# Reordering of the mLSTM chunk step on the tensor, vector and scalar engines, with the normaliser updates moved to another PSUM bank

A Trainium2 kernel in raw Bass, reviewed for correctness before it was run.

## The reference

~~~python
import math
import jax, jax.numpy as jnp
from jax import lax
import numpy as np
D_MODEL = 1024
BATCH = 1
SEQ = 1024
DEPTH = 1
M_HEADS = 4
M_QK_DIM = 128
M_V_DIM = 256
M_QK = M_HEADS * M_QK_DIM
M_WIDTH = M_HEADS * M_V_DIM
M_CHUNK = 64
CONV_WIDTH = 4
A_HEADS = 8
A_HEAD_DIM = 64
A_V_DIM = 2 * A_HEAD_DIM
A_QK = A_HEADS * 2 * A_HEAD_DIM
A_WIDTH = A_HEADS * A_V_DIM
Q_BLOCK = 128
ROPE_THETA = 500000.0
ROPE_DIMS = A_HEAD_DIM // 4
EPS = 1e-6
SPLIT_SIZES = (2 * M_QK, M_WIDTH, 4 * M_HEADS, M_WIDTH, M_WIDTH, A_QK, A_QK, A_WIDTH, A_WIDTH, 2 * D_MODEL)
IN_COLS = sum(SPLIT_SIZES)
kernel_name = "hybrid_mlstm_diffattn_gated_block"
def _rmsnorm(x, g):
    xf = x.astype(jnp.float32)
    y = xf * lax.rsqrt(jnp.mean(xf * xf, axis=-1, keepdims=True) + EPS)
    return (y * g.astype(jnp.float32)).astype(x.dtype)
def _rope_partial(x):
    S = x.shape[-2]
    half = ROPE_DIMS // 2
    inv = ROPE_THETA ** (-jnp.arange(0, ROPE_DIMS, 2, dtype=jnp.float32) / ROPE_DIMS)
    ang = jnp.arange(S, dtype=jnp.float32)[:, None] * inv[None, :]
    cos, sin = jnp.cos(ang), jnp.sin(ang)
    xf = x.astype(jnp.float32)
    x1, x2, rest = xf[..., :half], xf[..., half:ROPE_DIMS], xf[..., ROPE_DIMS:]
    out = jnp.concatenate([x1 * cos - x2 * sin, x2 * cos + x1 * sin, rest], axis=-1)
    return out.astype(x.dtype)
def _centred_dwconv(x, w, b):
    C = x.shape[-1]
    left = CONV_WIDTH // 2
    y = lax.conv_general_dilated(x, w[:, None, :].astype(x.dtype), window_strides=(1,),
                                 padding=[(left, CONV_WIDTH - 1 - left)],
                                 dimension_numbers=('NWC', 'WIO', 'NWC'), feature_group_count=C)
    return y + b.astype(x.dtype)
def _mlstm_chunkwise(q, k, v, i_pre, log_f):
    N, H, S, dk = q.shape
    dv = v.shape[-1]
    L = M_CHUNK
    nc = S // L
    f32 = jnp.float32
    q = q.astype(f32) * (dk ** -0.5)
    def chunk(t):
        return jnp.moveaxis(t.astype(f32).reshape(t.shape[:2] + (nc, L) + t.shape[3:]), 2, 0)
    qc, kc, vc, ic = chunk(q), chunk(k), chunk(v), chunk(i_pre)
    ac = jnp.cumsum(chunk(log_f), axis=-1)
    causal = jnp.tril(jnp.ones((L, L), dtype=bool))
    def body(carry, xs):
        C, n, m = carry
        qb, kb, vb, ib, ab = xs
        D = ab[..., :, None] - ab[..., None, :] + ib[..., None, :]
        D = jnp.where(causal, D, -jnp.inf)
        inter = ab + m[..., None]
        mj = jnp.maximum(inter, jnp.max(D, axis=-1))
        w_inter = jnp.exp(inter - mj)
        s = jnp.einsum('nhjd,nhsd->nhjs', qb, kb) * jnp.exp(D - mj[..., None])
        num = w_inter[..., None] * jnp.einsum('nhjd,nhde->nhje', qb, C) + jnp.einsum('nhjs,nhse->nhje', s, vb)
        den = w_inter * jnp.einsum('nhjd,nhd->nhj', qb, n) + jnp.sum(s, axis=-1)
        h = num / jnp.maximum(jnp.abs(den), jnp.exp(-mj))[..., None]
        A = ab[..., -1]
        g = A[..., None] - ab + ib
        m_new = jnp.maximum(A + m, jnp.max(g, axis=-1))
        wk = jnp.exp(g - m_new[..., None])
        decay = jnp.exp(A + m - m_new)
        C_new = decay[..., None, None] * C + jnp.einsum('nhs,nhsd,nhse->nhde', wk, kb, vb)
        n_new = decay[..., None] * n + jnp.einsum('nhs,nhsd->nhd', wk, kb)
        return (C_new, n_new, m_new), h
    init = (jnp.zeros((N, H, dk, dv), f32), jnp.zeros((N, H, dk), f32), jnp.zeros((N, H), f32))
    _, hs = lax.scan(body, init, (qc, kc, vc, ic, ac))
    return jnp.moveaxis(hs, 0, 2).reshape(N, H, S, dv)
def _diff_attention(q, k, v, lam):
    B, H, _, S, dh = q.shape
    nb = S // Q_BLOCK
    scale = dh ** -0.5
    qb = jnp.moveaxis(q.reshape(B, H, 2, nb, Q_BLOCK, dh), 3, 0)
    def block(qblk):
        s = jnp.einsum('bhcqd,bhckd->bhcqk', qblk, k).astype(jnp.float32) * scale
        p = jax.nn.softmax(s, axis=-1)
        a = p[:, :, 0] - lam * p[:, :, 1]
        return jnp.einsum('bhqk,bhke->bhqe', a, v.astype(jnp.float32))
    out = lax.map(block, qb)
    return jnp.moveaxis(out, 0, 2).reshape(B, H, S, 2 * dh).astype(v.dtype)
def _layer(x, layer_idx, pre_g, w_in, conv_w, conv_b, gate_b, m_norm_g, lambda_qk, a_norm_g,
           w_branch_m, w_branch_a, b_merge, w_out, post_g):
    B, S, _ = x.shape
    xn = _rmsnorm(x, pre_g)
    proj = xn @ w_in
    cuts = [int(c) for c in np.cumsum(SPLIT_SIZES)[:-1]]
    m_qk, m_v, m_g, m_o, m_z, a_q, a_k, a_v, a_z, g_merge = jnp.split(proj, cuts, axis=-1)
    m_qk = jax.nn.silu(_centred_dwconv(m_qk, conv_w, conv_b))
    mq, mk = jnp.split(m_qk, 2, axis=-1)
    mq = mq.reshape(B, S, M_HEADS, M_QK_DIM).transpose(0, 2, 1, 3)
    mk = mk.reshape(B, S, M_HEADS, M_QK_DIM).transpose(0, 2, 1, 3)
    mv = m_v.reshape(B, S, M_HEADS, M_V_DIM).transpose(0, 2, 1, 3)
    gates = (m_g.reshape(B, S, 4, M_HEADS) + gate_b).astype(jnp.float32).transpose(2, 0, 3, 1)
    i_fw, f_fw, i_bw, f_bw = gates[0], gates[1], gates[2], gates[3]
    q2 = jnp.concatenate([mq, jnp.flip(mq, 2)], axis=0)
    k2 = jnp.concatenate([mk, jnp.flip(mk, 2)], axis=0)
    v2 = jnp.concatenate([mv, jnp.flip(mv, 2)], axis=0)
    i2 = jnp.concatenate([i_fw, jnp.flip(i_bw, -1)], axis=0)
    lf2 = jax.nn.log_sigmoid(jnp.concatenate([f_fw, jnp.flip(f_bw, -1)], axis=0))
    h2 = _mlstm_chunkwise(q2, k2, v2, i2, lf2)
    h = h2[:B] + jnp.flip(h2[B:], 2)
    h = _rmsnorm(h.transpose(0, 2, 1, 3), m_norm_g.reshape(M_HEADS, M_V_DIM)).astype(x.dtype)
    h_a = jax.nn.sigmoid(m_o) * h.reshape(B, S, M_WIDTH) * jax.nn.silu(m_z)
    aq = _rope_partial(a_q.reshape(B, S, A_HEADS, 2, A_HEAD_DIM).transpose(0, 2, 3, 1, 4))
    ak = _rope_partial(a_k.reshape(B, S, A_HEADS, 2, A_HEAD_DIM).transpose(0, 2, 3, 1, 4))
    av = a_v.reshape(B, S, A_HEADS, A_V_DIM).transpose(0, 2, 1, 3)
    lam_init = 0.8 - 0.6 * math.exp(-0.3 * layer_idx)
    lq = lambda_qk.astype(jnp.float32)
    lam = jnp.exp(jnp.sum(lq[0] * lq[1])) - jnp.exp(jnp.sum(lq[2] * lq[3])) + lam_init
    o = _diff_attention(aq, ak, av, lam)
    o = _rmsnorm(o, a_norm_g).astype(jnp.float32) * (1.0 - lam_init)
    o = o.astype(x.dtype).transpose(0, 2, 1, 3).reshape(B, S, A_WIDTH)
    h_b = o * jax.nn.silu(a_z)
    g = jax.nn.sigmoid(g_merge + b_merge)
    g_a, g_b = jnp.split(g, 2, axis=-1)
    y = g_a * (h_a @ w_branch_m) + g_b * (h_b @ w_branch_a)
    out = y @ w_out
    return x + _rmsnorm(out, post_g)
def setup_inputs(seed: int = 0) -> dict:
    key = jax.random.key(seed)
    ks = jax.random.split(key, 16)
    f32 = jnp.float32
    nrm = lambda k, shp, s: (jax.random.normal(k, shp, f32) * s)
    x = nrm(ks[0], (BATCH, SEQ, D_MODEL), 1.0)
    pre_norm_g = 1.0 + nrm(ks[1], (DEPTH, D_MODEL), 0.02)
    w_in = nrm(ks[2], (DEPTH, D_MODEL, IN_COLS), D_MODEL ** -0.5)
    conv_w = nrm(ks[3], (DEPTH, CONV_WIDTH, 2 * M_QK), CONV_WIDTH ** -0.5)
    conv_b = nrm(ks[4], (DEPTH, 2 * M_QK), 0.02)
    f_base = jnp.linspace(3.0, 6.0, M_HEADS, dtype=f32)
    zero = jnp.zeros((M_HEADS,), f32)
    gate_base = jnp.stack([zero, f_base, zero, f_base])[None]
    gate_b = gate_base + nrm(ks[5], (DEPTH, 4, M_HEADS), 0.1)
    m_norm_g = 1.0 + nrm(ks[6], (DEPTH, M_WIDTH), 0.02)
    lambda_qk = nrm(ks[7], (DEPTH, 4, A_HEAD_DIM), 0.1)
    a_norm_g = 1.0 + nrm(ks[8], (DEPTH, A_V_DIM), 0.02)
    w_branch_m = nrm(ks[9], (DEPTH, M_WIDTH, D_MODEL), M_WIDTH ** -0.5)
    w_branch_a = nrm(ks[10], (DEPTH, A_WIDTH, D_MODEL), A_WIDTH ** -0.5)
    b_merge = nrm(ks[11], (DEPTH, 2 * D_MODEL), 0.02)
    w_out = nrm(ks[12], (DEPTH, D_MODEL, D_MODEL), D_MODEL ** -0.5)
    post_norm_g = 1.0 + nrm(ks[13], (DEPTH, D_MODEL), 0.02)
    return {"x": x, "pre_norm_g": pre_norm_g, "w_in": w_in, "conv_w": conv_w, "conv_b": conv_b,
            "gate_b": gate_b, "m_norm_g": m_norm_g, "lambda_qk": lambda_qk, "a_norm_g": a_norm_g,
            "w_branch_m": w_branch_m, "w_branch_a": w_branch_a, "b_merge": b_merge, "w_out": w_out,
            "post_norm_g": post_norm_g}
def reference(x, pre_norm_g, w_in, conv_w, conv_b, gate_b, m_norm_g, lambda_qk, a_norm_g,
              w_branch_m, w_branch_a, b_merge, w_out, post_norm_g):
    for l in range(DEPTH):
        x = _layer(x, l, pre_norm_g[l], w_in[l], conv_w[l], conv_b[l], gate_b[l], m_norm_g[l],
                   lambda_qk[l], a_norm_g[l], w_branch_m[l], w_branch_a[l], b_merge[l], w_out[l],
                   post_norm_g[l])
    return x
_drawn_inputs = setup_inputs
def setup_inputs(seed=0):
    import zlib
    import numpy as np
    out = dict(_drawn_inputs(seed))
    spreads = {}
    factors = {'conv_b': 7.969, 'm_norm_g': 7.125, 'a_norm_g': 4.69, 'b_merge': 8.0, 'post_norm_g': 3.88}
    for name, (base, spread) in spreads.items():
        noise = np.random.default_rng([zlib.crc32(name.encode()), seed]).standard_normal(out[name].shape)
        drawn = base * np.exp(spread * noise) if base else spread * noise
        out[name] = __import__('jax').numpy.asarray(drawn.astype(out[name].dtype))
    for name, factor in factors.items():
        out[name] = (out[name] * factor).astype(out[name].dtype)
    return out
~~~

## The kernel before

This version passed the check below.

Parts that the change does not touch are left out, as marked.

~~~python
import math
from contextlib import ExitStack
import numpy as np
import concourse.bass as bass
from concourse import mybir
P = 128
D = 1024
S = 1024
KT = D // P
ST = S // P
HALF = 512
MH, MQK, MV = 4, 128, 256
NC = S // P
AH, AD, AV = 8, 64, 128
CONV = 4
THETA, ROPE = 500000.0, AD // 4
EPS = 1e-6
LAM_INIT = 0.8 - 0.6 * math.exp(-0.3 * 0)
MASKED = -1e30
LARGEST = 80.0
SPLITS = (2 * MH * MQK, MH * MV, 4 * MH, MH * MV, MH * MV, 2 * AH * AD, 2 * AH * AD, AH * AV, AH * AV, 2 * D)
C_MQK, C_MV, C_MG, C_MO, C_MZ, C_AQ, C_AK, C_AV, C_AZ, C_GM, IN_COLS = (
    int(c) for c in np.cumsum((0,) + SPLITS))
G_M = 8
G_A = G_M + 8 * MH
G_GL = G_A + 4 * (AH - 1)
G_G = G_GL + 4
G_FA = G_G + 8
G_FB = G_FA + KT
G_O = G_FB + KT
G_END = G_O + KT
F32 = mybir.dt.float32
F32R = mybir.dt.float32r
ALU = mybir.AluOpType
ACT = mybir.ActivationFunctionType
AX_X = mybir.AxisListType.X
PASSES = ((0, 0), (0, 1), (1, 0))
QUARTER = 2 * P
QUARTERS = D // QUARTER
AHEAD = 6
SPLIT_K = 2
K_ID, K_REV, K_MASK, K_COS, K_SIN = 0, P, 2 * P, 4 * P, 4 * P + S
K_END = 4 * P + 2 * S
Q_B, Q_WINTER, Q_EMJ, Q_WK = range(4)
Q_ALL = 4
ROWS = 32 + MH
V_CW, V_CB, V_MG = 0, CONV * 2 * MH, (CONV + 1) * 2 * MH
V_BM, V_AG, V_ROWS = V_MG + KT, V_MG + 3 * KT, V_MG + 3 * KT + 1
PREP_DVE = ("wg_zero", "wg_hi", "wg_lo", "vecs", "conv0", "again", "bmerge", "pick",
# ... lines 50 to 52 left out
PREP_ACT = ("lam_exp", "exp_f", "ln_f", "decay", "w_inter", "emj", "w_k")
N_SMALL = 13
# ... lines 55 to 64 left out
V_ROUND = (0, 3)
# ... lines 66 to 70 left out
def hybrid_block(nc, x, pre_norm_g, w_in, conv_w, conv_b, gate_b, m_norm_g, lambda_qk, a_norm_g,
                 w_branch_m, w_branch_a, b_merge, w_out, post_norm_g, consts, out):
    ctx = ExitStack()
    with ctx:
        def sb(name, shape, dt=F32, at=ctx):
            return at.enter_context(nc.sbuf_tensor(name, shape, dt))
        def sem(name):
            return ctx.enter_context(nc.semaphore(name))
        def signal(name, per_head=1, base=0):
            return Signal(sem(name), per_head, base)
        spill_m = nc.dram_tensor("spill_m", [KT, P, S], F32, kind="Internal").ap()
        spill_a = nc.dram_tensor("spill_a", [KT, P, S], F32, kind="Internal").ap()
        m_rows = nc.dram_tensor("m_rows", [2, MH, S], F32, kind="Internal").ap()
        spill_g = nc.dram_tensor("spill_g", [2 * KT, P, S], F32, kind="Internal").ap()
# ... lines 85 to 201 left out
        ps = ctx.enter_context(nc.psum_tensor("ps", [P, 8, HALF], F32))
# ... lines 203 to 307 left out
        def _(sp):
# ... lines 309 to 334 left out
            for dst, src in small:
                sp.dma_start(dst, src, allow_slow_non_contiguous=True).then_inc(small_loaded, 16)
            assert len(small) == N_SMALL
            load_weights(0, 0, 0, 0, w_in_v, C_MQK)
# ... lines 339 to 550 left out
        def _(pe):
            def proj_half(base, per_head, h, j, half, moving=xs, amid=None, amid_at=KT // 2, begin=0, end=KT):
# ... lines 553 to 564 left out
                if end == KT:
                    mm.then_inc(proj_done, 1)
            def product(dst, st, mv, start=True, stop=True):
                for n, (a, b) in enumerate(PASSES):
                    mm = pe.matmul(dst, st(a), mv(b), start=(start and n == 0), stop=(stop and n == 2))
# ... lines 570 to 589 left out
            for half in range(2):
                mm = pe.matmul(ps[:, 6 + half, :], ones[0:1, :], pre_row[:, half * HALF:(half + 1) * HALF],
                               start=True, stop=True)
            mm.then_inc(gain_done, 1)
            for t in range(ST // 2):
# ... lines 595 to 616 left out
            for m in range(MH):
                for r in range(2):
                    at = 256 + 2 * NC * m + NC * r
                    mm = pe.matmul(ps[:, 7, at:at + NC], pick[:, r, m, :], r_dec[:], start=True, stop=True)
            mm.then_inc(prep_pe, 1)
            pe.wait_ge(prep_act, prep_act_at("w_k"))
# ... lines 623 to 630 left out
            pe.matmul(ps[:, 7, 0:NC * Q_ALL * MH], rev[:], colrev[:].rearrange("p c q m -> p (c q m)"),
                      start=True, stop=True).then_inc(prep_pe, 1)
            def tr_round(h, k, srcs, first=False):
                bank = (7, 2)[k % 2]
# ... lines 635 to 638 left out
                mm.then_inc(tr_done.sem, 1)
            def k_rounds(h):
                pe.wait_ge(conv_dve.sem, conv_dve.after(h + 1, 11))
                for i in range(2):
                    tr_round(h, 6 + i, [qkf[:, 1, c * P:(c + 1) * P] for c in range(4 * i, 4 * i + 4)])
            def v_rounds(h, e, first=False):
                g, _ = tile_no(G_M, 8, h, 6 + e)
                pe.wait_ge(proj_read, 2 * g + 2)
                for i in range(2):
                    tr_round(h, 4 + 4 * e + i, [vz[:, e, c * P:(c + 1) * P] for c in range(4 * i, 4 * i + 4)], first)
            def chunk(r, t):
                return t if r == 0 else NC - 1 - t
            def m_scores(h, t):
                if t == 0:
                    pe.wait_ge(qk_lo.sem, qk_lo.after(h, 1))
                    pe.wait_ge(tr_read.sem, tr_read.after(h - 1, 9))
                else:
                    pe.wait_ge(score_kept.sem, score_kept.after(h, t - 1))
                for r in range(2):
                    c = chunk(r, t)
                    sl = slice(c * P, (c + 1) * P)
                    mm = product(ps[:, 2, r * P:(r + 1) * P], lambda a: kT[:, a, sl], lambda b: qT[:, b, sl])
                mm.then_inc(score_done.sem, 1)
            def n_updates(h):
                pe.wait_ge(hcols.sem, hcols.after(h, 0))
                for c in range(NC):
                    at = MV + 4 + 2 * c
                    pe.matmul(ps[:, 7, at:at + 2], kseq[:, c], hc[:, c:16 - c:15 - 2 * c, Q_WK], start=True, stop=True)
            def m_products(h, t):
                if t > 0:
                    pe.wait_ge(clo_done.sem, clo_done.after(h, t - 1))
                    pe.wait_ge(num_done.sem, num_done.after(h, t - 1))
                    for r in range(2):
                        c = chunk(r, t)
                        sl = slice(c * P, (c + 1) * P)
                        mm = product(ps[:, (5, 3)[r], 0:MV + 2], lambda a: qT[:, a, sl], lambda b: cs[:, b, r, :])
                    mm.then_inc(inter_done.sem, 1)
                pe.wait_ge(ptlo_done.sem, ptlo_done.after(h, t))
                for r in range(2):
                    c = chunk(r, t)
                    mm = product(ps[:, (4, 7)[r], 0:MV + 2], lambda a: pt[:, a, r, :], lambda b: vS[:, b, c, :])
                mm.then_inc(intra_done.sem, 1)
                if t < NC - 1:
                    pe.wait_ge(kwlo_done.sem, kwlo_done.after(h, t))
                    if t > 0:
                        pe.wait_ge(state_done.sem, state_done.after(h, t - 1))
                    for r in range(2):
                        c = chunk(r, t)
                        mm = product(ps[:, 6, r * MV:(r + 1) * MV], lambda a: kw[:, a, r, :],
                                     lambda b: vS[:, b, c, 0:MV])
                    mm.then_inc(upd_done.sem, 1)
            def h_rounds(h, e):
                for i in range(2):
                    tr_round(h, 2 * e + i, [hacc[:, c, e * P:(e + 1) * P] for c in range(4 * i, 4 * i + 4)],
                             first=(e == 0))
            def m_head(h, last):
                proj_half(G_M, 8, h, 0, 0, amid=lambda: v_rounds(h - 1, 1))
                m_scores(h, 0)
                n_updates(h)
                for t in range(NC):
                    proj_half(G_M, 8, h, (t + 1) // 2, (t + 1) % 2)
                    m_products(h, t)
                    if t + 1 < NC // 2:
                        m_scores(h, t + 1)
                proj_half(G_M, 8, h, 4, 1)
                proj_half(G_M, 8, h, 5, 0)
                pe.wait_ge(num_done.sem, num_done.after(h, NC - 1))
                pe.wait_ge(hs_done.sem, hs_done.after(h))
                h_rounds(h, 0)
                proj_half(G_M, 8, h, 5, 1)
                h_rounds(h, 1)
                for half in range(2):
                    proj_half(G_M, 8, h, 6, half)
                proj_half(G_M, 8, h, 7, 0, amid=None if last else lambda: v_rounds(h, 0), amid_at=5)
                proj_half(G_M, 8, h, 7, 1, amid=None if last else lambda: k_rounds(h), amid_at=7)
            pe.wait_ge(prep_dve, prep_dve_at("col_bw"))
            proj_half(0, 0, 0, 7, 0, amid=lambda: v_rounds(-1, 0, first=True))
            proj_half(0, 0, 0, 7, 1, amid=lambda: k_rounds(-1))
            with pe.Fori(0, MH - 1) as h:
                m_head(h, False)
            m_head(MH - 1, True)
            def a_scores(h, q):
                if q == 0:
# ... lines 722 to 743 left out
            def pv(h, n):
# ... lines 745 to 749 left out
                for k in range(KT):
                    mm = product(ps[:, 7, 0:2 * P], lambda a: va[:, a, k, :], lambda b: at_s[:, b, k, :],
                                 start=(k == 0), stop=(k == KT - 1))
                mm.then_inc(a_pv.sem, 1)
            def squares(h, n):
                pe.wait_ge(a_osq.sem, a_osq.after(h, n))
                pe.matmul(ps[:, 7, 2 * P:4 * P], ones[:], osq[:], start=True, stop=True).then_inc(a_ss.sem, 1)
            def a_head(h, first, last):
                def filler(n, amid=None, begin=0, end=KT):
# ... lines 759 to 772 left out
                for q in range(ST):
# ... lines 774 to 781 left out
                    if q < 5:
                        filler(q + 1, amid=(lambda: v_round(1)) if q == 0 else None)
                    elif q == 5:
                        filler(6, end=4)
# ... lines 786 to 790 left out
                    if q % 2 == 1:
                        pv(h, q // 2)
            a_head(0, True, False)
            with pe.Fori(1, AH - 1) as h:
                a_head(h, False, False)
# ... lines 796 to 833 left out
        def _(dve):
# ... lines 835 to 844 left out
            def x_low(t):
                for i in range(2):
                    dve.wait_ge(x_hi, 2 * t + i + 1)
                    dst = slice(4 * i, 4 * i + 4), slice(t * P, (t + 1) * P)
                    dve.tensor_tensor(xs[:, 1, dst[0], dst[1]],
                                      ps[:, 2 + 2 * (t % 2) + i, :].rearrange("p (k s) -> p k s", k=4),
                                      xs[:, 0, dst[0], dst[1]].bitcast(F32), ALU.subtract).then_inc(x_lo, 1)
            def wg_cols(part):
                return wgs[:, part].rearrange("p k (kind r x) -> p k r kind x", kind=2, r=2)[:, :, :, :, 0:MH]
# ... lines 854 to 926 left out
            def qk_low(hn, j):
                dve.wait_ge(qk_hi.sem, qk_hi.after(hn, j))
                dve.tensor_tensor((qT, kT)[j][:, 1], qkf[:, j], (qT, kT)[j][:, 0].bitcast(F32),
                                  ALU.subtract).then_inc(qk_lo.sem, 1)
            def v_low(hn, e):
                for i in range(2):
                    dve.wait_ge(tr_hi.sem, tr_hi.after(hn, 2 * e + i))
                    dve.tensor_tensor(vS[:, 1, 4 * i:4 * i + 4, e * P:(e + 1) * P],
                                      ps[:, (7, 2)[i], :].rearrange("p (c d) -> p c d", c=4),
                                      vS[:, 0, 4 * i:4 * i + 4, e * P:(e + 1) * P].bitcast(F32),
                                      ALU.subtract).then_inc(tr_read.sem, 1)
            dve.wait_ge(rows_set, 7)
            gate_rows(r_i, 0, ("i_fw", "i_bw"))
# ... lines 940 to 942 left out
            dve.wait_ge(prep_act, prep_act_at("ln_f"))
            mark(dve.scalar_tensor_tensor(r_f[:], r_f[:], 0.0, r_t[:], ALU.min, ALU.subtract), "log_f")
            after_step("log_f")
            mark(dve.tensor_tensor_scan(r_t[:], r_reset[:], r_f[:], 0.0, ALU.mult, ALU.add), "a")
            after_step("a")
            mark(dve.tensor_tensor(r_i[:], r_i[:], r_t[:], ALU.subtract), "b")
            mark(dve.tensor_copy(chunks(r_carry)[:, 1:NC, 0], chunks(r_t)[:, 0:NC - 1, P - 1]), "carry")
            after_step("carry")
# ... lines 951 to 954 left out
            after_step("m_prev")
            mark(dve.tensor_tensor(r_dec[:], r_mp[:], m_end, ALU.subtract), "decay")
            wide = [ROWS, NC, P]
            mark(dve.tensor_tensor(chunks(r_winter), r_mp[:].unsqueeze(2).to_broadcast(wide), chunks(r_m),
                                   ALU.subtract), "w_inter")
            mark(dve.tensor_tensor(r_t[:], r_t[:], r_m[:], ALU.add), "a_plus_m")
            mark(dve.tensor_tensor(chunks(r_wk), chunks(r_i), m_end.unsqueeze(2).to_broadcast(wide),
                                   ALU.subtract), "w_k")
            mark(dve.tensor_copy(r_reset[32:32 + MH], r_m[32:32 + MH, ::-1]), "m_rev")
            conv_taps(0, 0)
# ... lines 965 to 968 left out
            mark(dve.scalar_tensor_tensor(neglam[:], lams[:, 3:4], -LAM_INIT, lams[:, 2:3], ALU.add,
                                          ALU.subtract), "neglam")
            conv_final(0, 0)
            dve.wait_ge(prep_pe, 4)
# ... lines 973 to 981 left out
            ones_cols = ones[:, 0:2 * NC].rearrange("p (c two) -> p c two", two=2)
            dve.tensor_copy(vS[:, 0, :, MV:MV + 2], ones_cols)
            dve.tensor_scalar(vS[:, 1, :, MV:MV + 2], ones_cols, 0.0, None, ALU.mult)
            conv_final(0, 1)
            qk_low(0, 0)
            qk_low(0, 1)
            v_low(0, 1)
            def gate_clamp(h, e, part):
                g, _ = tile_no(G_M, 8, h, 2 * e + part)
                dve.wait_ge(proj_read, 2 * g + 2)
                src = rawb[:] if part == 0 else zg[:, e]
                if part == 0 and e == 1:
                    dve.wait_ge(gate_dve.sem, gate_dve.after(h, 2))
                dve.tensor_scalar(ab[:, part], src, -1.0, LARGEST, ALU.mult, ALU.min).then_inc(gate_dve.sem, 1)
            def gate_sum(h, e):
                dve.wait_ge(gate_act.sem, gate_act.after(h, 5 * e + 3))
                dve.tensor_tensor(ab[:, 1], ab[:, 0], ab[:, 1], ALU.add).then_inc(gate_dve.sem, 1)
            def gate_final(h, e):
                dve.wait_ge(gate_act.sem, gate_act.after(h, 5 * e + 4))
                dve.scalar_tensor_tensor(zg[:, e], zg[:, e], hg[:, e:e + 1], ab[:, 1], ALU.mult,
                                         ALU.mult).then_inc(gate_dve.sem, 1)
            def chunk(r, t):
                return t if r == 0 else NC - 1 - t
            def m_step(h, t):
                dve.wait_ge(w_done.sem, w_done.after(h, t))
                if t < NC // 2:
                    dve.wait_ge(score_done.sem, score_done.after(h, t))
                    scores = ps[:, 2, 0:2 * P].rearrange("p (r j) -> p r j", r=2)
                else:
                    dve.wait_ge(score_kept.sem, score_kept.after(h, NC - 1 - t))
                    scores = sc[:, NC - 1 - t, ::-1]
                dve.tensor_tensor(wt[:], scores, wt[:], ALU.mult).then_inc(ptf_done.sem, 1)
                dve.wait_ge(pthi_done.sem, pthi_done.after(h, t))
                dve.tensor_tensor(pt[:, 1], wt[:], pt[:, 0].bitcast(F32), ALU.subtract).then_inc(ptlo_done.sem, 1)
                if t < NC - 1:
                    dve.wait_ge(kwhi_done.sem, kwhi_done.after(h, t))
                    for r in range(2):
                        lo = dve.scalar_tensor_tensor(kw[:, 1, r], kseq[:, chunk(r, t)], hc[:, 8 * r + t, Q_WK:Q_WK + 1],
                                                      kw[:, 0, r].bitcast(F32), ALU.mult, ALU.subtract)
                    lo.then_inc(kwlo_done.sem, 1)
                if t == 1:
                    clear_pads()
                if t == 2:
                    gate_clamp(h, 0, 0)
                elif t == 4:
                    gate_clamp(h, 0, 1)
                elif t == 5:
                    gate_sum(h, 0)
                elif t == 6:
                    gate_final(h, 0)
                    gate_clamp(h, 1, 0)
                if t > 0:
                    dve.wait_ge(intersc_done.sem, intersc_done.after(h, t - 1))
                def add_intra(r):
                    src = ps[:, (4, 7)[r], 0:MV + 2]
                    if t > 0:
                        return dve.tensor_tensor(num[:, r], src, num[:, r], ALU.add)
                    return dve.tensor_copy(num[:, r], src)
                dve.wait_ge(intra_done.sem, intra_done.after(h, t))
                add_intra(0)
                if t < NC - 1:
                    dve.wait_ge(upd_done.sem, upd_done.after(h, t))
                    upd = ps[:, 6, :].rearrange("p (r e) -> p r e", r=2)
                    def nup(r):
                        at = MV + 4 + 2 * chunk(r, t) + r
                        return ps[:, 7, at:at + 1].to_broadcast([P, 2])
                    if t == 0:
                        dve.tensor_copy(cf[:, :, 0:MV], upd)
                        for r in range(2):
                            d = dve.tensor_copy(cf[:, r, MV:MV + 2], nup(r))
                    else:
                        dve.wait_ge(clo_done.sem, clo_done.after(h, t - 1))
                        for r in range(2):
                            dve.scalar_tensor_tensor(cf[:, r, 0:MV], cf[:, r, 0:MV], hd[:, 8 * r + t:8 * r + t + 1],
                                                     upd[:, r], ALU.mult, ALU.add)
                            d = dve.scalar_tensor_tensor(cf[:, r, MV:MV + 2], cf[:, r, MV:MV + 2],
                                                         hd[:, 8 * r + t:8 * r + t + 1], nup(r), ALU.mult, ALU.add)
                    d.then_inc(state_done.sem, 1)
                add_intra(1).then_inc(num_done.sem, 1)
                dve.wait_ge(num_done.sem, num_done.after(h, t))
                dve.tensor_scalar(dsm[:, 0], num[:, :, MV], -1.0, None, ALU.mult).then_inc(den_chain.sem, 1)
                dve.wait_ge(den_chain.sem, den_chain.after(h, 3 * t))
                for r in range(2):
                    d = dve.scalar_tensor_tensor(dsm[:, 1, r:r + 1], num[:, r, MV:MV + 1],
                                                 hc[:, 8 * r + t, Q_EMJ:Q_EMJ + 1], dsm[:, 0, r:r + 1],
                                                 ALU.max, ALU.max)
                d.then_inc(den_chain.sem, 1)
                dve.wait_ge(den_chain.sem, den_chain.after(h, 3 * t + 1))
                dve.reciprocal(dsm[:, 2], dsm[:, 1]).then_inc(den_chain.sem, 1)
                if t < NC - 1:
                    dve.wait_ge(chi_done.sem, chi_done.after(h, t))
                    dve.tensor_tensor(cs[:, 1], cf[:], cs[:, 0].bitcast(F32), ALU.subtract).then_inc(clo_done.sem, 1)
                dve.wait_ge(den_chain.sem, den_chain.after(h, 3 * t + 2))
                if t > 0:
                    dve.wait_ge(h_done.sem, h_done.after(h, t - 1))
                for r in range(2):
                    c = chunk(r, t)
                    if t < NC // 2:
                        d = dve.tensor_scalar(hacc[:, c], num[:, r, 0:MV], dsm[:, 2, r:r + 1], None, ALU.mult)
                    else:
                        d = dve.scalar_tensor_tensor(hacc[:, c], num[:, r, 0:MV], dsm[:, 2, r:r + 1], hacc[:, c],
                                                     ALU.mult, ALU.add)
                d.then_inc(h_done.sem, 1)
            def h_out(h, e):
                for k in (2 * e, 2 * e + 1):
                    i = k % 2
# ... lines 1088 to 1110 left out
            def k_low(hh, comps=(0, 1)):
                for c in comps:
                    dve.wait_ge(a_qk_hi.sem, a_qk_hi.after(hh, c))
                    dve.tensor_tensor(ks[own[c], c, 1], qkf[own[c], 1], ks[own[c], c, 0].bitcast(F32),
                                      ALU.subtract).then_inc(a_qk_lo.sem, 1)
            def q_low(hh, c):
                dve.wait_ge(a_qk_hi.sem, a_qk_hi.after(hh, 2 + c))
                dve.tensor_tensor(qs[own[1 - c], c], qkf[own[c], 0], qs[own[c], c].bitcast(F32),
                                  ALU.subtract).then_inc(a_qk_lo.sem, 1)
            def m_head(h, last):
                dve.tensor_copy(hc[:], col[:, :, :, bass.ds(h, 1)].rearrange("p c q one -> p c (q one)")) \
                    .then_inc(hcols.sem, 1)
                dve.tensor_copy(hd[:], decay[:, bass.ds(h, 1), :].rearrange("p one c -> p (one c)")).then_inc(hcols.sem, 1)
# ... lines 1124 to 1156 left out
            with dve.Fori(0, MH - 1) as h:
                m_head(h, False)
            m_head(MH - 1, True)
            def mix(h, q):
                b = q % 2
# ... lines 1162 to 1171 left out
            def maxima(h, q):
                for c in range(2):
                    dve.wait_ge(a_score.sem, a_score.after(h, 2 * q + c))
                    dve.tensor_reduce(nmax[:, q % 2, c:c + 1], ps[:, 2 + 2 * c:4 + 2 * c, :].rearrange("p b k -> p (b k)"),
                                      AX_X, ALU.max, negate=True).then_inc(a_max.sem, 1)
            def a_low_round(h, k, dst):
                dve.wait_ge(a_tr_hi.sem, a_tr_hi.after(h, k))
                dve.tensor_tensor(dst(1), ps[:, 6, :].rearrange("p (k s) -> p k s", k=4), dst(0).bitcast(F32),
                                  ALU.subtract).then_inc(a_tr_read.sem, 1)
            def v_dst(i):
                return lambda p: va[:, p, 4 * i:4 * i + 4, :]
# ... lines 1183 to 1235 left out
            def h_low(n, k):
                h = (hT, xs)[n]
                dve.wait_ge(h_hi, KT * n + k + 1)
                dve.tensor_tensor(h[:, 1, k], h[:, 1, k].bitcast(F32), h[:, 0, k].bitcast(F32),
                                  ALU.subtract).then_inc(h_lo, 1)
            for k in range(KT):
                h_low(0, k)
            def merge(n, base):
                def pair(c):
                    for par in range(2):
# ... lines 1246 to 1258 left out
                        else:
# ... lines 1260 to 1263 left out
                            dve.tensor_tensor(ys[:, 1, bass.ds(2 * c + par, 1), :].rearrange("p one s -> p (one s)"), yd,
                                              ys[:, 0, bass.ds(2 * c + par, 1), :].rearrange(
                                                  "p one s -> p (one s)").bitcast(F32),
                                              ALU.subtract).then_inc(y_lo, 1)
                if n == 0:
                    for c in range(KT // 2):
# ... lines 1270 to 1307 left out
        def _(act):
# ... lines 1309 to 1311 left out
            def split_high(base, per_head, h, j):
                _, b = tile_no(base, per_head, h, j)
                act.wait_ge(raw_loaded[b], 16 * ((per_head // 2) * h + ((base + j) // 2 + 1)))
                act.activation(wsp[b][:, 0], raw[b][:], ACT.Copy).then_inc(w_high, 1)
            def read_half(base, per_head, h, j, half, dst, scale=1.0, bias=None):
                g, _ = tile_no(base, per_head, h, j)
                act.wait_ge(proj_done, 2 * g + half + 1)
                if bias is None:
                    act.activation(dst, ps[:, half, :], ACT.Copy, scale=scale).then_inc(proj_read, 1)
                else:
                    act.activation(dst, ps[:, half, :], ACT.Identity, bias=bias).then_inc(proj_read, 1)
# ... lines 1323 to 1332 left out
            def x_high(t):
                for i in range(2):
                    act.wait_ge(x_tr, 2 * t + i + 1)
                    act.activation(xs[:, 0, 4 * i:4 * i + 4, t * P:(t + 1) * P],
                                   ps[:, 2 + 2 * (t % 2) + i, :].rearrange("p (k s) -> p k s", k=4),
                                   ACT.Copy).then_inc(x_hi, 1)
            act.wait_ge(consts_set, 1)
            for t in range(ST):
# ... lines 1341 to 1357 left out
            def qk_high(hn, j):
                act.wait_ge(conv_dve.sem, conv_dve.after(hn, 10 + j))
                act.activation((qT, kT)[j][:, 0], qkf[:, j], ACT.Copy).then_inc(qk_hi.sem, 1)
            def read_conv_half(base, per_head, h, j, tile, half):
                at = CONV // 2 + half * HALF
                read_half(base, per_head, h, tile, half, conv_in[j][:, at:at + HALF])
            def k_rows(h):
                for i in range(2):
                    act.wait_ge(tr_done.sem, tr_done.after(h, 6 + i))
                    act.activation(kseq[:, 4 * i:4 * i + 4], ps[:, (7, 2)[i], :].rearrange("p (c d) -> p c d", c=4),
                                   ACT.Copy).then_inc(tr_read.sem, 1)
            def v_high(h, e):
                for i in range(2):
                    act.wait_ge(tr_done.sem, tr_done.after(h, 4 + 4 * e + i))
                    act.activation(vS[:, 0, 4 * i:4 * i + 4, e * P:(e + 1) * P],
                                   ps[:, (7, 2)[i], :].rearrange("p (c d) -> p c d", c=4),
                                   ACT.Copy).then_inc(tr_hi.sem, 1)
            def read_gate(base, per_head, h, j, half, n, buf, bias):
                if half == 0 and not (isinstance(n, int) and n < 2):
# ... lines 1377 to 1423 left out
            v_high(-1, 1)
            def chunk(r, t):
                return t if r == 0 else NC - 1 - t
            def gate_exp_ln(h, e, part):
                act.wait_ge(gate_dve.sem, gate_dve.after(h, 4 * e + part))
                exp_ln(ab[:, part], gate_act.sem, gate_act.after(h, 5 * e + 2 * part))
            def gate_exp(h, e):
                act.wait_ge(gate_dve.sem, gate_dve.after(h, 4 * e + 2))
                act.activation(ab[:, 1], ab[:, 1], ACT.Exp, scale=-1.0).then_inc(gate_act.sem, 1)
            def read_oz(h, n):
                j, half = divmod(n, 2)
                cols = slice(half * HALF, (half + 1) * HALF)
                if n == 4:
                    act.wait_ge(gate_dve.sem, gate_dve.after(h, 0))
                read_half(G_M, 8, h, j, half, rawb[:, cols] if j % 2 == 0 else zg[:, j // 2, cols])
            def read_qk(h, j, half, last):
                if not last:
                    read_conv_half(G_M, 8, h, j, 4 + j, half)
                else:
                    read_rope(G_M, 8, h, 0, 2 * j, half)
            def m_step(h, t, last):
                if t == 0:
                    act.wait_ge(hcols.sem, hcols.after(h, 0))
                    act.wait_ge(w_arg_set, h + 1)
                else:
                    act.wait_ge(ptlo_done.sem, ptlo_done.after(h, t - 1))
                for r in range(2):
                    c = chunk(r, t)
                    a = act.activation(wt[:, r], w_arg[:, r, c * P:(c + 1) * P], ACT.Exp,
                                       bias=hc[:, 8 * r + t, Q_B:Q_B + 1])
                a.then_inc(w_done.sem, 1)
                act.wait_ge(ptf_done.sem, ptf_done.after(h, t))
                if t > 0:
                    act.wait_ge(intra_done.sem, intra_done.after(h, t - 1))
                act.activation(pt[:, 0], wt[:], ACT.Copy).then_inc(pthi_done.sem, 1)
                if t < NC // 2:
                    act.activation(sc[:, t], ps[:, 2, 0:2 * P].rearrange("p (r j) -> p r j", r=2),
                                   ACT.Copy).then_inc(score_kept.sem, 1)
                if t < NC - 1:
                    if t > 0:
                        act.wait_ge(upd_done.sem, upd_done.after(h, t - 1))
                    else:
                        act.wait_ge(tr_read.sem, tr_read.after(h - 1, 7))
                    for r in range(2):
                        a = act.activation(kw[:, 0, r], kseq[:, chunk(r, t)], ACT.Copy,
                                           scale=hc[:, 8 * r + t, Q_WK:Q_WK + 1])
                    a.then_inc(kwhi_done.sem, 1)
                if t == 3:
                    gate_exp_ln(h, 0, 0)
                elif t == 5:
                    gate_exp_ln(h, 0, 1)
                elif t == 6:
                    gate_exp(h, 0)
                elif t == 7:
                    gate_exp_ln(h, 1, 0)
                if t < NC - 1:
                    read_oz(h, t + 1)
                else:
                    read_qk(h, 0, 0, last)
                if t > 0:
                    act.wait_ge(inter_done.sem, inter_done.after(h, t - 1))
                    act.wait_ge(h_done.sem, h_done.after(h, t - 1))
                    for r in range(2):
                        a = act.activation(num[:, r], ps[:, (5, 3)[r], 0:MV + 2], ACT.Copy,
                                           scale=hc[:, 8 * r + t, Q_WINTER:Q_WINTER + 1])
                    a.then_inc(intersc_done.sem, 1)
                if t < NC - 1:
                    act.wait_ge(state_done.sem, state_done.after(h, t))
                    act.activation(cs[:, 0], cf[:], ACT.Copy).then_inc(chi_done.sem, 1)
            own = (slice(0, AD), slice(AD, P))
            def k_high(hh):
                if is_zero(hh):
                    act.wait_ge(rope_k0, 3)
                else:
                    act.wait_ge(rope_done, 3 * (4 * hh + 3) + 3)
                for c in range(2):
                    act.activation(ks[own[c], c, 0], qkf[own[c], 1], ACT.Copy).then_inc(a_qk_hi.sem, 1)
            def q_high(hh, comps=(0, 1)):
                for c in comps:
                    act.activation(qs[own[c], c], qkf[own[c], 0], ACT.Copy).then_inc(a_qk_hi.sem, 1)
            def read_rope(base, per_head, h, hh, n, half):
                if half == 0 and not is_zero(hh):
# ... lines 1506 to 1508 left out
            def m_head(h, last):
# ... lines 1510 to 1514 left out
                act.wait_ge(h_done.sem, h_done.after(h, NC - 1))
                junk = kseq[:].rearrange("p c d -> p (c d)").bitcast(mybir.dt.bfloat16)
                for c in range(NC):
                    a = act.activation(junk[:, c * MV:(c + 1) * MV], hacc[:, c], ACT.Square,
# ... lines 1519 to 1558 left out
            with act.Fori(0, MH - 1) as h:
                m_head(h, False)
            m_head(MH - 1, True)
            def exps(h, q, comps=(0, 1)):
                b = q % 2
# ... lines 1564 to 1569 left out
            def high_round(h, k, dst):
                act.wait_ge(a_tr.sem, a_tr.after(h, k))
                act.activation(dst, ps[:, 6, :].rearrange("p (k s) -> p k s", k=4), ACT.Copy).then_inc(a_tr_hi.sem, 1)
            def at_dst(q, i):
                return at_s[:, 0, 4 * i:4 * i + 4, (q % 2) * P:(q % 2 + 1) * P]
            def o_read(h, n):
                act.wait_ge(a_pv.sem, a_pv.after(h, n))
                if n > 0:
                    act.wait_ge(a_ost.sem, a_ost.after(h, 2 * (n - 1)))
                act.activation(of[:], ps[:, 7, 0:2 * P], ACT.Copy).then_inc(a_of.sem, 1)
            def o_rstd(h, n):
                act.wait_ge(a_ss.sem, a_ss.after(h, n))
# ... lines 1582 to 1644 left out
            def h_high(n, k):
                h = (hT, xs)[n]
                act.wait_ge(h_loaded[k], 16 * (n + 1))
                act.activation(h[:, 0, k], h[:, 1, k].bitcast(F32), ACT.Copy).then_inc(h_hi, 1)
            for c in range(4):
                for j in range(2):
                    act.activation(fbias[:, j:j + 1], bmerge[:, 8 + j + 2 * c:9 + j + 2 * c], ACT.Copy).then_inc(bias_set, 1)
                    act.wait_ge(bias_set, 2 * c + (j + 1))
                    for half in range(2):
                        read_gate(G_G, 2, c, j, half, 8 + j + 2 * c, qkf, fbias[:, j:j + 1])
                    h_high(0, 2 * c + j)
            def merge_pair(n, base, c):
                for par in range(2):
# ... lines 1658 to 1669 left out
                    if n == 1:
                        act.wait_ge(f_y, 2 * c + par + 1)
                        act.sem_inc(step_begun, 1)
                        act.activation(ys[:, 0, bass.ds(2 * c + par, 1), :].rearrange("p one s -> p (one s)"),
                                       ya[:, bass.ds(2 * c + par, 1), :].rearrange("p one s -> p (one s)"),
                                       ACT.Copy).then_inc(y_hi, 1)
            def merge(n, base):
                if n == 0:
# ... lines 1678 to 1706 left out
_INS = ["x", "pre_norm_g", "w_in", "conv_w", "conv_b", "gate_b", "m_norm_g", "lambda_qk", "a_norm_g",
# ... lines 1708 to 1725 left out
def kernel(**inputs):
# ... lines 1727 to 1731 left out
    args = [nc.dram_tensor(n, a.shape, mybir.dt.from_np(a.dtype), kind="ExternalInput").ap()
            for n, a in arrays.items()]
    out = nc.dram_tensor("out", (1, S, D), F32, kind="ExternalOutput").ap()
# ... lines 1735 to 1738 left out
~~~

## The change

The change shortens the recurrent chain of the mLSTM chunk loop. Each step now does the state update (scaled keys, `upd`, `cf`) before the intra-chunk product, so that `state_done` no longer waits for `intersc_done` or `intra_done`. The normaliser products of `n_updates` move from PSUM bank 7 to bank 3, because the vector engine now reads them while the tensor engine may be writing the intra product into bank 7.

~~~diff
--- before.py
+++ after.py
@@ -662,9 +662,9 @@
             def n_updates(h):
                 pe.wait_ge(hcols.sem, hcols.after(h, 0))
                 for c in range(NC):
                     at = MV + 4 + 2 * c
-                    pe.matmul(ps[:, 7, at:at + 2], kseq[:, c], hc[:, c:16 - c:15 - 2 * c, Q_WK], start=True, stop=True)
+                    pe.matmul(ps[:, 3, at:at + 2], kseq[:, c], hc[:, c:16 - c:15 - 2 * c, Q_WK], start=True, stop=True)
             def m_products(h, t):
                 if t > 0:
                     pe.wait_ge(clo_done.sem, clo_done.after(h, t - 1))
                     pe.wait_ge(num_done.sem, num_done.after(h, t - 1))
@@ -672,13 +672,8 @@
                         c = chunk(r, t)
                         sl = slice(c * P, (c + 1) * P)
                         mm = product(ps[:, (5, 3)[r], 0:MV + 2], lambda a: qT[:, a, sl], lambda b: cs[:, b, r, :])
                     mm.then_inc(inter_done.sem, 1)
-                pe.wait_ge(ptlo_done.sem, ptlo_done.after(h, t))
-                for r in range(2):
-                    c = chunk(r, t)
-                    mm = product(ps[:, (4, 7)[r], 0:MV + 2], lambda a: pt[:, a, r, :], lambda b: vS[:, b, c, :])
-                mm.then_inc(intra_done.sem, 1)
                 if t < NC - 1:
                     pe.wait_ge(kwlo_done.sem, kwlo_done.after(h, t))
                     if t > 0:
                         pe.wait_ge(state_done.sem, state_done.after(h, t - 1))
@@ -686,8 +681,13 @@
                         c = chunk(r, t)
                         mm = product(ps[:, 6, r * MV:(r + 1) * MV], lambda a: kw[:, a, r, :],
                                      lambda b: vS[:, b, c, 0:MV])
                     mm.then_inc(upd_done.sem, 1)
+                pe.wait_ge(ptlo_done.sem, ptlo_done.after(h, t))
+                for r in range(2):
+                    c = chunk(r, t)
+                    mm = product(ps[:, (4, 7)[r], 0:MV + 2], lambda a: pt[:, a, r, :], lambda b: vS[:, b, c, :])
+                mm.then_inc(intra_done.sem, 1)
             def h_rounds(h, e):
                 for i in range(2):
                     tr_round(h, 2 * e + i, [hacc[:, c, e * P:(e + 1) * P] for c in range(4 * i, 4 * i + 4)],
                              first=(e == 0))
@@ -1010,16 +1010,16 @@
                 else:
                     dve.wait_ge(score_kept.sem, score_kept.after(h, NC - 1 - t))
                     scores = sc[:, NC - 1 - t, ::-1]
                 dve.tensor_tensor(wt[:], scores, wt[:], ALU.mult).then_inc(ptf_done.sem, 1)
-                dve.wait_ge(pthi_done.sem, pthi_done.after(h, t))
-                dve.tensor_tensor(pt[:, 1], wt[:], pt[:, 0].bitcast(F32), ALU.subtract).then_inc(ptlo_done.sem, 1)
                 if t < NC - 1:
                     dve.wait_ge(kwhi_done.sem, kwhi_done.after(h, t))
                     for r in range(2):
                         lo = dve.scalar_tensor_tensor(kw[:, 1, r], kseq[:, chunk(r, t)], hc[:, 8 * r + t, Q_WK:Q_WK + 1],
                                                       kw[:, 0, r].bitcast(F32), ALU.mult, ALU.subtract)
                     lo.then_inc(kwlo_done.sem, 1)
+                dve.wait_ge(pthi_done.sem, pthi_done.after(h, t))
+                dve.tensor_tensor(pt[:, 1], wt[:], pt[:, 0].bitcast(F32), ALU.subtract).then_inc(ptlo_done.sem, 1)
                 if t == 1:
                     clear_pads()
                 if t == 2:
                     gate_clamp(h, 0, 0)
@@ -1029,23 +1029,19 @@
                     gate_sum(h, 0)
                 elif t == 6:
                     gate_final(h, 0)
                     gate_clamp(h, 1, 0)
-                if t > 0:
-                    dve.wait_ge(intersc_done.sem, intersc_done.after(h, t - 1))
                 def add_intra(r):
                     src = ps[:, (4, 7)[r], 0:MV + 2]
                     if t > 0:
                         return dve.tensor_tensor(num[:, r], src, num[:, r], ALU.add)
                     return dve.tensor_copy(num[:, r], src)
-                dve.wait_ge(intra_done.sem, intra_done.after(h, t))
-                add_intra(0)
                 if t < NC - 1:
                     dve.wait_ge(upd_done.sem, upd_done.after(h, t))
                     upd = ps[:, 6, :].rearrange("p (r e) -> p r e", r=2)
                     def nup(r):
                         at = MV + 4 + 2 * chunk(r, t) + r
-                        return ps[:, 7, at:at + 1].to_broadcast([P, 2])
+                        return ps[:, 3, at:at + 1].to_broadcast([P, 2])
                     if t == 0:
                         dve.tensor_copy(cf[:, :, 0:MV], upd)
                         for r in range(2):
                             d = dve.tensor_copy(cf[:, r, MV:MV + 2], nup(r))
@@ -1056,8 +1052,12 @@
                                                      upd[:, r], ALU.mult, ALU.add)
                             d = dve.scalar_tensor_tensor(cf[:, r, MV:MV + 2], cf[:, r, MV:MV + 2],
                                                          hd[:, 8 * r + t:8 * r + t + 1], nup(r), ALU.mult, ALU.add)
                     d.then_inc(state_done.sem, 1)
+                if t > 0:
+                    dve.wait_ge(intersc_done.sem, intersc_done.after(h, t - 1))
+                dve.wait_ge(intra_done.sem, intra_done.after(h, t))
+                add_intra(0)
                 add_intra(1).then_inc(num_done.sem, 1)
                 dve.wait_ge(num_done.sem, num_done.after(h, t))
                 dve.tensor_scalar(dsm[:, 0], num[:, :, MV], -1.0, None, ALU.mult).then_inc(den_chain.sem, 1)
                 dve.wait_ge(den_chain.sem, den_chain.after(h, 3 * t))
@@ -1451,15 +1451,8 @@
                     c = chunk(r, t)
                     a = act.activation(wt[:, r], w_arg[:, r, c * P:(c + 1) * P], ACT.Exp,
                                        bias=hc[:, 8 * r + t, Q_B:Q_B + 1])
                 a.then_inc(w_done.sem, 1)
-                act.wait_ge(ptf_done.sem, ptf_done.after(h, t))
-                if t > 0:
-                    act.wait_ge(intra_done.sem, intra_done.after(h, t - 1))
-                act.activation(pt[:, 0], wt[:], ACT.Copy).then_inc(pthi_done.sem, 1)
-                if t < NC // 2:
-                    act.activation(sc[:, t], ps[:, 2, 0:2 * P].rearrange("p (r j) -> p r j", r=2),
-                                   ACT.Copy).then_inc(score_kept.sem, 1)
                 if t < NC - 1:
                     if t > 0:
                         act.wait_ge(upd_done.sem, upd_done.after(h, t - 1))
                     else:
@@ -1467,8 +1460,15 @@
                     for r in range(2):
                         a = act.activation(kw[:, 0, r], kseq[:, chunk(r, t)], ACT.Copy,
                                            scale=hc[:, 8 * r + t, Q_WK:Q_WK + 1])
                     a.then_inc(kwhi_done.sem, 1)
+                act.wait_ge(ptf_done.sem, ptf_done.after(h, t))
+                if t > 0:
+                    act.wait_ge(intra_done.sem, intra_done.after(h, t - 1))
+                act.activation(pt[:, 0], wt[:], ACT.Copy).then_inc(pthi_done.sem, 1)
+                if t < NC // 2:
+                    act.activation(sc[:, t], ps[:, 2, 0:2 * P].rearrange("p (r j) -> p r j", r=2),
+                                   ACT.Copy).then_inc(score_kept.sem, 1)
                 if t == 3:
                     gate_exp_ln(h, 0, 0)
                 elif t == 5:
                     gate_exp_ln(h, 0, 1)
~~~

## The check

The check is the build for the chip, then a run in the instruction-level simulator with its race detector on. The run must end, and the outputs must be finite and agree with the reference within bounds. The ways it can end:

A. it passes
B. a data race: two accesses to the same memory (SBUF, PSUM or DRAM) that nothing orders, a PSUM bank conflict among them
C. a semaphore race: a wait that different increments can meet, or an increment or clear that is not ordered with a wait and can change what the wait sees
D. deadlock or hang: instructions wait on each other for ever, whether the build finds the cycle, the simulator stops, or the run times out
E. NaN or inf turns up in an output or on the way
F. wrong values: finite, but they differ from the reference by more than the check allows
G. a read of memory that was never written or still holds another tile's data, or an access out of bounds
H. the build refuses the kernel: no space, an operand or instruction that the hardware rules do not allow, or a check of the builder such as low-precision accumulation
I. the chip stops the program with an error

## The review, before the run

**Bank 3 (least trusted).**
- It now holds the inter product for r=1 in columns 0..257 and the normaliser columns 260..275, from `at = MV + 4 + 2 * c` with c ≤ 7. The columns are disjoint and fit the 512 of a bank. A later `start=True` clears written bits but not data, as it did in bank 7.
- PE write against DVE read: `nup` at t is read after `upd_done` t. PE issues inter t before upd t, so inter t has finished. Inter t+1 waits `num_done.after(h, t - 1)` in its own numbering, and DVE increments that after the `nup` reads. Ordered.
- PE write against ACT read: ACT's read leads to `intersc_done`, then DVE's `num_done`, then the next inter product. Ordered.
- Head change: PE passes `num_done.after(h, NC - 1)` before the next head's `n_updates`. For head 0, the x transposes in bank 3 are read before PE passes its wait for `x_lo` at `2 * ST`, and PE has also waited for `col_bw`.
- ACT read against DVE read: for t = 1..6, ACT reads `ps[:, (5, 3)[r], 0:MV + 2]` after `inter_done`, and DVE reads `ps[:, 3, at:at + 1]` after `upd_done`. The `intersc_done` wait now comes after the `nup` reads, so nothing orders the two. They share no element and neither writes, so no value can change under a byte or read/write rule. The Trainium skill's PSUM page says two reading engines on one bank and quadrant also collide on silicon. A detector with that rule would report this pair.

**Banks 4, 6, 7, 2.**
- Intra t writes banks 4 and 7 after `ptlo_done` t, which follows DVE's step t-1 `add_intra` reads in program order.
- Bank 6 is rewritten only after `state_done` t-1.
- Scores in bank 2 still wait for `score_kept`, and ACT's copy follows `ptf_done`.
- Leaving `nup` in bank 7 would now have raced with intra, so the move was needed.

**SBUF buffers.**
- `kw`: ACT writes it after `upd_done` t-1. At t=0 the previous head's upd 6 is covered by ACT's earlier wait on `state_done` 6. DVE's low part follows `kwhi_done`.
- `wt`: ACT rewrites it after `ptlo_done` t-1, and DVE's `wt` reads precede that increment.
- `pt`: ACT rewrites it after `intra_done` t-1.
- `cf`: rewritten after `clo_done` t-1, which follows `chi_done`, so ACT has read it.
- `num`: ACT writes after `h_done` t-1, and DVE adds after `intersc_done` and `intra_done`. Both waits still precede `add_intra(0)`.
- `vS`: upd 0 no longer waits for `ptlo_done`, but `m_scores` at t=0 waits `tr_read.after(h - 1, 9)`, and `kwlo_done` follows `v_low` on DVE.

**Deadlock, one step.**
- ACT: `w_done`, then `kwhi` (needs upd t-1), then `pthi` (needs ptf t and intra t-1).
- DVE: ptf, kwlo, ptlo, upd wait, state, intersc and intra waits, num.
- PE: inter (needs clo and num t-1), upd (needs kwlo), intra (needs ptlo).
- No edge points back within a step. ACT raises `intersc_done` before it waits `state_done`, and `state_done` no longer needs intersc.
- At t=7 the kw and upd blocks are skipped on all three engines.
- Gates: `gate_sum` at t=5 needs ACT's t=5 `gate_exp_ln`, which follows pthi 5 and needs only DVE's t=4 clamp. At t=6, `gate_final` needs `gate_exp`, whose input was signalled at t=5. Both still resolve.

**Counts.** No increment was added or removed. Per head, `upd_done`, `state_done`, `kwlo_done` and `kwhi_done` get 7; `intra_done`, `ptlo_done` and `num_done` get 8; `inter_done` and `intersc_done` get 7. ACT's `tr_read` wait at t=0 has the same value and still stands directly before the `kw` write.

**Numerics and rules.** The arithmetic and operands are the same. The `cf` update still has one PSUM tensor input. `nup` is written in every head before its first read.

The one open point is the unordered ACT/DVE read pair in bank 3. A race normally needs a write, so a pass is somewhat more likely than a report.

A 0.56, B 0.35, C 0.01, D 0.03, E 0.01, F 0.02, G 0.01, H 0.01, I 0.00

Forecast: A

## The result

The version failed with a data race.

~~~text
PsumBankConflict: PSUM bank conflict (core 0): DVE READ(ps) and the earlier Activation READ(ps) both use PSUM bank 3, partitions 0-31, and nothing orders them: the earlier instruction is Activation instruction #108 and engine DVE is only synchronized with Activation instructions through #104. Two engines may not access one 2048-byte PSUM bank within the same 32-partition quadrant at the same time, reads included and whether or not their bytes overlap (here partitions 0-127 on Activation and 0-127 on DVE): the bank is one single-ported RAM per partition and the hardware does not arbitrate. On trn2 the NEFF runs to completion and NRT reports TRAINIUM_NC_ERROR_TYPE_PSUM_COLLISION (NRT_EXEC_COMPLETED_WITH_ERR, code 1004), a colliding read can return corrupted data and a colliding Activation or DVE write is mostly dropped; measured for every pairing of a PE write, an Activation read or write and a DVE read or write in one block, clean across quadrants and across banks. Order the two with a semaphore wait, or put them on different banks. (neuron-cc's scheduler fences such pairs, in a pass concourse does not run; Tile serializes the accesses to each PSUM bank.)
Prior Instruction I-8143 : ACT Activation out=[dt.float32@num_set+258:[[516, 128], [1, 258]]] in=[dt.float32@ps_set+1536:[[4096, 128], [1, 258]], 0, dt.float32@head_cols_set+37:[[64, 128], [1, 1]], 0] func=ActivationFunctionType.Copy  update:S[intersc_done]++1
Current Instruction I-6130 : DVE TensorScalarPtr out=[dt.float32@state_f32_set+256:[[516, 128], [1, 2]]] in=[dt.float32@state_f32_set+256:[[516, 128], [1, 2]], dt.float32@head_decay_set+1:[[16, 128], [1, 1]], dt.float32@ps_set+1798:[[4096, 128], [0, 2]]] op0=AluOpType.mult reverse0=False op1=AluOpType.add reverse1=False apply_transpose=False is_tensor_scalar_addr=False is_scalar_tensor_tensor=True is_tensor_tensor_scan=False negate_second_output=False 
~~~

## The repair

A later version passed the same check. Against the failing version:

~~~diff
--- before.py
+++ after.py
@@ -1024,18 +1024,20 @@
                 if t == 2:
                     gate_clamp(h, 0, 0)
                 elif t == 4:
                     gate_clamp(h, 0, 1)
                 elif t == 5:
                     gate_sum(h, 0)
                 elif t == 6:
                     gate_final(h, 0)
                     gate_clamp(h, 1, 0)
+                if t > 0:
+                    dve.wait_ge(intersc_done.sem, intersc_done.after(h, t - 1))
                 def add_intra(r):
                     src = ps[:, (4, 7)[r], 0:MV + 2]
                     if t > 0:
                         return dve.tensor_tensor(num[:, r], src, num[:, r], ALU.add)
                     return dve.tensor_copy(num[:, r], src)
                 if t < NC - 1:
                     dve.wait_ge(upd_done.sem, upd_done.after(h, t))
                     upd = ps[:, 6, :].rearrange("p (r e) -> p r e", r=2)
                     def nup(r):
@@ -1047,20 +1049,18 @@
                             d = dve.tensor_copy(cf[:, r, MV:MV + 2], nup(r))
                     else:
                         dve.wait_ge(clo_done.sem, clo_done.after(h, t - 1))
                         for r in range(2):
                             dve.scalar_tensor_tensor(cf[:, r, 0:MV], cf[:, r, 0:MV], hd[:, 8 * r + t:8 * r + t + 1],
                                                      upd[:, r], ALU.mult, ALU.add)
                             d = dve.scalar_tensor_tensor(cf[:, r, MV:MV + 2], cf[:, r, MV:MV + 2],
                                                          hd[:, 8 * r + t:8 * r + t + 1], nup(r), ALU.mult, ALU.add)
                     d.then_inc(state_done.sem, 1)
-                if t > 0:
-                    dve.wait_ge(intersc_done.sem, intersc_done.after(h, t - 1))
                 dve.wait_ge(intra_done.sem, intra_done.after(h, t))
                 add_intra(0)
                 add_intra(1).then_inc(num_done.sem, 1)
                 dve.wait_ge(num_done.sem, num_done.after(h, t))
                 dve.tensor_scalar(dsm[:, 0], num[:, :, MV], -1.0, None, ALU.mult).then_inc(den_chain.sem, 1)
                 dve.wait_ge(den_chain.sem, den_chain.after(h, 3 * t))
                 for r in range(2):
                     d = dve.scalar_tensor_tensor(dsm[:, 1, r:r + 1], num[:, r, MV:MV + 1],
                                                  hc[:, 8 * r + t, Q_EMJ:Q_EMJ + 1], dsm[:, 0, r:r + 1],
~~~

## Which parts matter

Each of these was run through the same check:

- only the part of the repair at lines 1033 to 1033 (from `def add_intra(r):`) of the failing version: passed the check
- only the part of the repair at lines 1056 to 1057 (from `if t > 0:`) of the failing version: failed with a data race, as before

## Why

The fault is a pair of reads of PSUM bank 3 by two engines with nothing to order them. Two edits of the change make it together.

The first edit moves the normaliser columns. `n_updates` now writes `ps[:, 3, at:at + 2]`, and `nup` returns `ps[:, 3, at:at + 1].to_broadcast([P, 2])`. Bank 3 also holds the inter product for r=1, which the scalar engine reads as `ps[:, (5, 3)[r], 0:MV + 2]`.

The second edit moves `dve.wait_ge(intersc_done.sem, intersc_done.after(h, t - 1))` below the `cf` update. Before the change it stood above the `nup` reads.

The tool's operands give the place.
- On the scalar engine, `ps_set+1536` is 3 × 512, the start of bank 3. `head_cols_set+37` is 9 × 4 + 1, so 8r + t = 9 and the quantity is `Q_WINTER`: r=1, t=1.
- On the vector engine, `ps_set+1798` is 1536 + 262, so `MV + 4 + 2 * chunk(r, t) + r` = 262, which gives chunk 1 and r=0. `head_decay_set+1` is 8r + t = 1, so again t=1.

Both instructions thus belong to `m_step` at t=1, the first step with an inter product.

At t=1 the tensor engine issues the inter product, then the update, then the intra product. The scalar engine reads banks 5 and 3 after `inter_done`. The vector engine reads `nup` after `upd_done` and `clo_done`. `upd_done` shows that the inter product was written, but not that the scalar engine has read it.

The last scalar-engine work of that step that the vector engine has waited for is the `pt` copy, through `pthi_done`. The printed code then gives the scalar engine the `sc` copy, one read in `read_oz` and the two `num` reads. That is four instructions later, which agrees with "through #104" and "#108" if waits carry no number of their own.

The columns are disjoint (0 to 257 against 260 to 275) and both accesses are reads. The rule goes by bank and 32-partition quadrant, with reads included, so neither fact helps.

The repair has two parts, and the runs decide between them. Adding the `intersc_done` wait before `def add_intra(r):` passed alone. Deleting the later wait, without the added one, failed with a data race as before. The added lines are therefore the cure. The deletion only drops a wait that the earlier one already satisfies.

The cure is real. `intersc_done` rises on the second `num` read, the one from bank 3, so the vector engine starts its `nup` reads after that read has finished. The opposite order was already held: the next inter product waits for `num_done`, which comes after the `nup` reads. At t=0 there is no inter read, and at t=7 there is no `nup` read.

The price is that `state_done` waits for `intersc_done` again, which gives back part of what the reordering sought. How much time that costs is not shown. Nor is it shown whether another bank for the normaliser columns would also have passed (not run).

## On a chip

Yes, if the two reads overlap in time. The Trainium skill's page "PSUM — Partial Sum Buffer" says that a scalar-engine read and a vector-engine read of one bank and quadrant raise `PSUM_COLLISION` on trn2, that the run ends with status 1004, and that colliding readers mostly get wrong data. Whether the two overlap on a chip in this kernel is not shown.

## The review in hindsight

The review found the very pair that failed. It named both reads and the trips t = 1..6, said that the moved `intersc_done` wait left them unordered, and cited the rule that reads collide too. It then chose A.

The step that went wrong is "A race normally needs a write, so a pass is somewhat more likely than a report." That assumed that the detector judges PSUM by bytes and by read or write. The wording of case B already counts a PSUM bank conflict as a data race, and the page the review cited counts reads against reads.

The line "They share no element and neither writes, so no value can change under a byte or read/write rule" is true of such a rule, but it settles nothing here: under the bank rule that the review states next, neither a shared element nor a write is needed.

The code held the answer. Before the change the wait on `intersc_done` stood above `nup`; after it, no line between the scalar engine's `num` read and `nup` orders the two. An open suspicion with a stated hardware rule behind it should have set the forecast to B.

## What to carry to other kernels

When data moves to another PSUM bank, list every engine that reads or writes that bank, and find a semaphore wait between each pair on different engines in the same 32-partition quadrant. Disjoint columns do not excuse a pair, and neither does the fact that both are reads. When a wait is moved down to shorten a chain, check every access it used to precede: here the wait that guards `num` would, left in place, also have ordered the two reads of bank 3.
